# A change to a kernel

A Trainium2 kernel in raw Bass. Each change is traced through the code before it is run; then its result is given, and at the end why.

## The inputs

From the reference program:

~~~python
D_MODEL = 1024
BATCH = 1
SEQ = 128
DEPTH = 2
DEC_BATCH = 1
DEC_SEQ = 256
PAST_LEN = 128
GRID_W = 64
N_Q_HEADS = 8
N_KV_HEADS = 2
GQA_GROUP = N_Q_HEADS // N_KV_HEADS
HEAD_DIM = 64
AXIS_DIM = HEAD_DIM // 2
ATTN_WIDTH = N_Q_HEADS * HEAD_DIM
KV_WIDTH = N_KV_HEADS * HEAD_DIM
ROPE_THETA = 10000.0
Q_BLOCK = 128
HGRN_HEADS = 4
HGRN_K = 128
HGRN_V = 128
HGRN_WIDTH = HGRN_HEADS * HGRN_K
HGRN_CHUNK = 64
N_EXPERTS = 16
N_GROUPS = 4
EXPERTS_PER_GROUP = N_EXPERTS // N_GROUPS
TOP_K = 2
D_FF = 512
EPS = 1e-6
IN_WIDTHS = (ATTN_WIDTH, KV_WIDTH, KV_WIDTH, HGRN_WIDTH, HGRN_WIDTH, HGRN_WIDTH, HGRN_WIDTH, HGRN_WIDTH, D_MODEL, D_MODEL)
IN_COLS = ATTN_WIDTH + 2 * KV_WIDTH + 5 * HGRN_WIDTH + 2 * D_MODEL
kernel_name = 'hybrid_gqa_hgrn2_moe_diffusion_step'
F32 = jnp.float32
_drawn_inputs = setup_inputs
def setup_inputs(seed: int = 0) -> dict:
    key = jax.random.key(seed)
    ks = jax.random.split(key, 32)
    def nrm(k, shape, scale=1.0):
        return jax.random.normal(k, shape, F32) * scale
    return {
        'x_prompt': nrm(ks[0], (BATCH, SEQ, D_MODEL)),
        'x_sample': nrm(ks[1], (DEC_BATCH, DEC_SEQ, D_MODEL)),
        'cache_k': nrm(ks[2], (DEC_BATCH, DEPTH, N_KV_HEADS, PAST_LEN, HEAD_DIM)),
        'cache_v': nrm(ks[3], (DEC_BATCH, DEPTH, N_KV_HEADS, PAST_LEN, HEAD_DIM)),
        'state_fwd': nrm(ks[4], (DEC_BATCH, DEPTH, HGRN_HEADS, HGRN_K, HGRN_V), 0.5),
        'state_bwd': nrm(ks[5], (DEC_BATCH, DEPTH, HGRN_HEADS, HGRN_K, HGRN_V), 0.5),
        'c': nrm(ks[6], (DEC_BATCH, D_MODEL)),
        'c_ctx': nrm(ks[7], (D_MODEL,)),
        'norm1_w': 1.0 + nrm(ks[8], (DEPTH, D_MODEL), 0.02),
        'norm2_w': 1.0 + nrm(ks[9], (DEPTH, D_MODEL), 0.02),
        'w_mod': nrm(ks[10], (DEPTH, D_MODEL, 6 * D_MODEL), 0.5 * D_MODEL ** -0.5),
        'b_mod': nrm(ks[11], (DEPTH, 6 * D_MODEL), 0.02),
        'w_in': nrm(ks[12], (DEPTH, D_MODEL, IN_COLS), D_MODEL ** -0.5),
        'q_norm_w': 1.0 + nrm(ks[13], (DEPTH, HEAD_DIM), 0.02),
        'k_norm_w': 1.0 + nrm(ks[14], (DEPTH, HEAD_DIM), 0.02),
        'hgrn_lb_fwd': 1.0 + nrm(ks[15], (DEPTH, HGRN_WIDTH), 0.1),
        'hgrn_lb_bwd': 1.0 + nrm(ks[16], (DEPTH, HGRN_WIDTH), 0.1),
        'hgrn_norm_w': 1.0 + nrm(ks[17], (DEPTH, HGRN_V), 0.02),
        'w_br_attn': nrm(ks[18], (DEPTH, ATTN_WIDTH, D_MODEL), ATTN_WIDTH ** -0.5),
        'w_br_hgrn': nrm(ks[19], (DEPTH, HGRN_WIDTH, D_MODEL), HGRN_WIDTH ** -0.5),
        'w_out': nrm(ks[20], (DEPTH, D_MODEL, D_MODEL), D_MODEL ** -0.5),
        'w_router': nrm(ks[21], (D_MODEL, N_EXPERTS), D_MODEL ** -0.5),
        'b_router': nrm(ks[22], (N_EXPERTS,), 0.01),
        'w_exp_gate': nrm(ks[23], (DEPTH, N_EXPERTS, D_MODEL, D_FF), D_MODEL ** -0.5),
        'w_exp_up': nrm(ks[24], (DEPTH, N_EXPERTS, D_MODEL, D_FF), D_MODEL ** -0.5),
        'w_exp_down': nrm(ks[25], (DEPTH, N_EXPERTS, D_FF, D_MODEL), D_FF ** -0.5),
    }
def setup_inputs(seed=0):
    import zlib
    import numpy as np
    out = dict(_drawn_inputs(seed))
    spreads = {}
    factors = {'cache_k': 3.142,
     'state_fwd': 8.0,
     'state_bwd': 8.0,
     'norm1_w': 2.798,
     'q_norm_w': 8.0,
     'k_norm_w': 2.86,
     'hgrn_norm_w': 4.239}
    for name, (base, spread) in spreads.items():
        noise = np.random.default_rng([zlib.crc32(name.encode()), seed]).standard_normal(out[name].shape)
        drawn = base * np.exp(spread * noise) if base else spread * noise
        out[name] = __import__('jax').numpy.asarray(drawn.astype(out[name].dtype))
    for name, factor in factors.items():
        out[name] = (out[name] * factor).astype(out[name].dtype)
    return out
~~~

## The kernel

This version passes the check below. Parts that the changes do not touch are left out, as marked.

~~~python
from contextlib import ExitStack
import numpy as np
import concourse.bass as bass
from concourse import mybir
F32 = mybir.dt.float32
I32 = mybir.dt.int32
U8 = mybir.dt.uint8
ALU = mybir.AluOpType
ACT = mybir.ActivationFunctionType
AX = mybir.AxisListType
P = 128
D = 1024
KC = D // P
NT = 3
# ... lines 15 to 17 left out
HH, HK = 4, 128
SEG = HH * NT
# ... lines 20 to 30 left out
MODS = 12
MOD_FIRST = 4
MOD_BEHIND = {"hq": 4, "ff": 6, "fb": 8, "i": 10}
MOD_LEV = 12
MOD_LATE = 20
MIX_UNITS = [[("mod", m) for m in range(MOD_FIRST)]
             + [("q", 0), ("kv", 0)]
             + [u for kind, m in MOD_BEHIND.items() for u in ((kind, 0), ("mod", m), ("mod", m + 1))]
             + [("g", 0), ("ga", 0), ("ga", 1)] + [("mod", m) for m in range(MOD_LEV, MOD_LATE)]
             + [("wba", 0), ("gh", 0), ("gh", 1), ("wbh", 0), ("wo", 0), ("wo", 1)]
             + [("mod", m) for m in range(MOD_LATE, DEPTH * MODS)]]
MIX_UNITS += [[u for u in MIX_UNITS[0] if u[0] != "mod"]] * (DEPTH - 1)
MIX_SLOTS = 4
NU = [len(u) for u in MIX_UNITS]
UNIT_NO = [{u: n for n, u in enumerate(units)} for units in MIX_UNITS]
LAST_GROUP = {"q": NT - 1, "kv": NT - 1, "hq": HH - 1, "ff": HH - 1, "fb": HH - 1, "i": NT - 1, "g": NT - 1,
              "wba": KC - 1, "wbh": KC - 1}
def last_group(unit):
    kind, i = unit
    if kind == "mod":
        return unit
    if kind in ("ga", "gh"):
# ... lines 53 to 57 left out
COL0 = {("q", 0): 0, ("kv", 0): 512, ("hq", 0): 768, ("ff", 0): 1280, ("fb", 0): 1792, ("i", 0): 2304,
        ("g", 0): 2816, ("ga", 0): 3328, ("ga", 1): 3840, ("gh", 0): 4352, ("gh", 1): 4864}
def mod_groups(first, last):
    return [(kind, m + i) for m in range(first, last, 2) for kind in ("mod", "ms") for i in range(2)]
GROUPS = [[("mod", m) for m in range(MOD_FIRST)]
          + [("q", t) for t in range(NT)] + [("kv", t) for t in range(NT)]
          + [g for kind, m in MOD_BEHIND.items()
             for g in [(kind, i) for i in range(NT if kind == "i" else HH)] + mod_groups(m, m + 2)]
          + [("g", t) for t in range(NT)] + [("ga", j) for j in range(KC)] + mod_groups(MOD_LEV, MOD_LATE)
          + [("wba", j) for j in range(KC)]
          + [(k, j) for j in range(KC) for k in ("gh", "wbh")]
          + [("wo", n) for n in range(2 * NT)] + mod_groups(MOD_LATE, DEPTH * MODS)]
GROUPS += [[g for g in GROUPS[0] if g[0] not in ("mod", "ms")]] * (DEPTH - 1)
ALL_GROUPS = [(L, g) for L in range(DEPTH) for g in GROUPS[L]]
GROUP_NO = {lg: n for n, lg in enumerate(ALL_GROUPS)}
ATT_STEPS = 4 * NT
# ... lines 74 to 81 stand in the diff
Y0 = 16 * (MAX_EXTRA * BLK // P) // 3
V0 = 3
C_ID, C_TRI, C_ONE, C_IOTA, C_E64, C_OB, C_BEFORE, C_COS, C_SIN, C_SEL = 0, 128, 256, 384, 448, 464, 480, 496, 624, 752
NCONST = 784
def shape_constants():
# ... lines 87 to 100 left out
    ang = np.concatenate([ar, ar, ac, ac], 1)
    sign = np.tile(np.repeat([-1.0, 1.0], 16), 2).astype(np.float32)
    for t in range(2):
        c[:, C_COS + HD * t:C_COS + HD * (t + 1)] = np.cos(ang[t * P:(t + 1) * P])
# ... lines 105 to 116 stand in the diff
    mod_scr = nc.dram_tensor("mod_scr", [DEPTH, 2, 6 * D], F32, kind="Internal").ap()
    y_scr = nc.dram_tensor("y_scr", [YROWS, D], F32, kind="Internal").ap()
    with ExitStack() as ctx:
        def sb(name, shape, dt=F32):
# ... lines 121 to 129 left out
        gen = sb("gen", [P, 9240])
        const = sb("const", [P, NCONST])
        masks = sb("masks", [P, LEV_STEPS, P], U8)
# ... lines 133 to 144 left out
        dec = sb("dec", [P, 2, SEG])
# ... lines 146 to 154 left out
        S = ring[:, 4:6, :].rearrange("p a b -> p (a b)")
# ... lines 156 to 162 left out
        PT = S[:, 7168:7936].rearrange("p (u k) -> p u k", u=2)
        AT = S[:, 1536:3072].rearrange("p (s t) -> p s t", s=SEG)
        E = [S[:, 3072:4608], S[:, 4608:6144]]
        orow = E[1].rearrange("p (t c) -> p t c", t=NT)
# ... lines 167 to 172 stand in the diff
        kg = [gen[:, 1536:3072], gen[:, 3072:4608]]
        Cflat = [gen[:, 4608:6156], gen[:, 6156:7704]]
        Cs = [c.rearrange("p (s t) -> p s t", s=SEG) for c in Cflat]
        v_rows = gen[:, 7704:9240].rearrange("p (t c) -> p t c", t=NT)
        recT = qh.rearrange("p (h t) -> p h t", h=HH)
        kdT = [c[:, 0:1024].rearrange("p (b c) -> p b c", b=2) for c in Cflat]
        St_out = kg[0][:, 0:1024].rearrange("p (d h v) -> p d h v", d=2, h=HH)
        St2 = kg[1][:, 0:1024].rearrange("p (d h v) -> p d h v", d=2, h=HH)
        mergedT = hrow[:, :, :].rearrange("p t c -> p (t c)").rearrange("p (j t) -> p j t", j=KC)
        gs = E[0][:, 0:768].rearrange("p (b t) -> p b t", b=2)
        wo_tmp = W[0][:, 0:1024].rearrange("p (b c) -> p b c", b=2)
        off = [0]
        def g(n):
            off[0] += n
            assert off[0] <= 9240 - 512 * (DEPTH * MODS - MOD_LATE)
# ... lines 188 to 210 left out
        masks32 = S[:, 0:LEV_STEPS * P].bitcast(I32)
# ... lines 212 to 261 left out
        at_outv = sem("at_outv")
# ... lines 263 to 266 left out
        C_ready = sem("C_ready")
# ... lines 268 to 270 left out
        lv_D = sem("lv_D")
        lv_E = sem("lv_E")
        lv_W = sem("lv_W")
        lv_mm = sem("lv_mm")
        lv_mask = sem("lv_mask")
        fin_D = sem("fin_D")
        fin_E = sem("fin_E")
        fin_W = sem("fin_W")
        kd_T = sem("kd_T")
        kd_Tv = sem("kd_Tv")
# ... lines 281 to 364 left out
        def _(sp):
# ... lines 366 to 373 left out
            def unit(L, name):
                s = UNIT_NO[L][name] % MIX_SLOTS
                kind, i = name
                dst = ring[:, s, :].rearrange("p (k n) -> p k n", k=KC)
                if kind == "mod":
                    c0 = 512 * (i % MODS)
                    src = a["w_mod"][i // MODS].rearrange("(k p) n -> p k n", p=P)[:, :, c0:c0 + 512]
                elif kind == "wba" or kind == "wbh":
                    dst = ring[:, s, :].rearrange("p (k n) -> p k n", k=4)
                    src = a["w_br_attn" if kind == "wba" else "w_br_hgrn"][L].rearrange("(k p) n -> p k n", p=P)
                elif kind == "wo":
                    src = a["w_out"][L].rearrange("(k p) n -> p k n", p=P)[:, :, 512 * i:512 * (i + 1)]
                else:
                    width = 256 if kind == "kv" else 512
                    c0 = COL0[name]
                    dst = dst[:, :, 0:width]
                    src = a["w_in"][L].rearrange("(k p) n -> p k n", p=P)[:, :, c0:c0 + width]
                sp.dma_start(dst, src).then_inc(landed[s], 16)
            def expert(L, e, s0, part):
                if part < 2:
                    src = a[("w_exp_gate", "w_exp_up")[part]][L, e, :, :].rearrange("(k p) n -> p k n", p=P)
                    dst = ring[:, s0 + part, :].rearrange("p (k n) -> p k n", k=KC)
                else:
                    src = a["w_exp_down"][L, e, :, :].rearrange("(k p) n -> p k n", p=P)
                    dst = ring[:, s0 + part, :].rearrange("p (k n) -> p k n", k=4)
                return sp.dma_start(dst, src).then_inc(landed[s0 + part], 16)
# ... lines 400 to 446 left out
        def _(pool):
# ... lines 448 to 452 left out
            def load_norm(L, which):
                src = a[("norm1_w", "norm2_w")[which]][L:L + 1, :]
                pool.dma_start(nw[:, :], src.broadcast_to([P, D])).then_inc(nw_in, 16)
            def load_mod(L, v, dst, s):
                for cnd in range(2):
                    src = mod_scr[L, cnd:cnd + 1, v * D:(v + 1) * D]
                    pool.dma_start(modb[:, dst, cnd, :], src.broadcast_to([P, D])).then_inc(s, 16)
# ... lines 460 to 470 left out
            for n, (dst, name, w) in enumerate(((qnw, "q_norm_w", HD), (knw, "k_norm_w", HD), (hnw, "hgrn_norm_w", HK))):
                for L in range(DEPTH):
                    pool.dma_start(dst[:, L, :], a[name][L:L + 1, :].broadcast_to([P, w])).then_inc(small_in, 16)
            pool.dma_start(wr[:, :, :], a["w_router"].rearrange("(k p) e -> p k e", p=P)).then_inc(small_in, 16)
            pool.dma_start(br[:, :], a["b_router"].rearrange("(a e) -> a e", a=1).broadcast_to([P, NE])).then_inc(small_in, 16)
            pool.dma_start(masks32, a["masks"]).then_inc(small_in, 16)
            for L in range(DEPTH):
# ... lines 478 to 484 left out
                for d, n in enumerate(("state_fwd", "state_bwd")):
                    pool.dma_start(St[:, d, :, :], a[n][0, L].rearrange("h k v -> k h v")).then_inc(ctx_in, 16)
                load_norm(L, 1)
                for n in range(2 * NT):
# ... lines 489 to 498 left out
                    if t > 0:
# ... lines 500 to 509 left out
                                                      bc(sin[:, :, b, :], [P, heads, 2, 16], 1), ALU.mult)
                        link(last)
                        last = pool.tensor_tensor(x, A, B, ALU.add)
                    if not isq:
# ... lines 514 to 542 stand in the diff
                    pool.wait_ge(mod_stored[b], mods_stored(MOD_LATE if L == 0 else DEPTH * MODS))
                load_mod(L, 2, 2, gate_in)
                pool.wait_ge(group, gno(L, ("wba", KC - 1)) + 1)
                pool.wait_ge(o_mm, NT * (L + 1))
# ... lines 547 to 565 left out
        def _(act):
# ... lines 567 to 572 left out
            for i, r in enumerate(range(NE * BLK, YROWS, P)):
# ... lines 574 to 578 left out
            act.activation(lbe[:, 1:3, :], lbe[:, 1:3, :], ACT.Exp).then_inc(lb_ready, 1)
# ... lines 580 to 582 left out
            def mod_copy(m):
                ps = sync_group(0, ("mod", m))
                if 2 <= m < MOD_FIRST + 2:
                    act.wait_ge(mod_bc, min(m - 1, MOD_FIRST))
                elif MOD_FIRST + 2 <= m < MOD_LATE:
                    act.wait_ge(mod_stored[m % 2], mods_stored(m - m % 2))
                act.copy(mod_parts(m), ps).then_inc(mod_evac, 1)
            def mod_store(m):
                ps = sync_group(0, ("ms", m))
                act.copy(mod_parts(m)[0:32, :], ps[0:32, :]).then_inc(ms_evac, 1)
                act.wait_ge(ms_evac, m - MOD_FIRST + 1)
                for cnd in range(2):
                    dst = mod_scr[m // MODS, cnd:cnd + 1, 512 * (m % MODS):512 * (m % MODS + 1)]
                    act.dma_start(dst, mod_parts(m)[16 * cnd:16 * cnd + 1, :]).then_inc(mod_stored[m % 2], 16)
            def mods_behind(L, kind):
                if L == 0:
                    m = MOD_BEHIND[kind]
                    mod_copy(m)
                    mod_copy(m + 1)
                    mod_store(m)
                    mod_store(m + 1)
            def norm(L, which):
                for t in range(NT):
# ... lines 606 to 612 left out
                    elif t == 0:
# ... lines 614 to 616 left out
                if L == 0 and which == 1:
                    mod_copy(MOD_LATE)
                    mod_copy(MOD_LATE + 1)
# ... lines 620 to 623 left out
            def att(L, k):
                if k < ATT_STEPS:
                    nk = P if k % NT == 0 else 3 * P
                    c0 = 80 + 8 * (k % 2)
                    act.wait_ge(at_max, ATT_STEPS * L + k + 1)
                    if k >= 2:
                        act.wait_ge(at_PT, ATT_STEPS * L + k - 1)
                    for u in range(2):
                        act.activation(prob[:, k % 2, u, 0:nk], bank[2 + u][:, 0:nk], ACT.Exp,
                                       bias=stat[:, c0 + 2 + u:c0 + 3 + u], scale=float(HD) ** -0.5,
                                       accum_out=stat[:, c0 + 4 + u:c0 + 5 + u]).then_inc(at_exp, 1)
                if 1 <= k <= ATT_STEPS:
                    nk = P if (k - 1) % NT == 0 else 3 * P
                    act.wait_ge(at_PT, ATT_STEPS * L + k)
                    if k >= 2:
# ... lines 639 to 647 stand in the diff
                        mod_copy(m)
                norm(L, 0)
                for h in range(HH - 1):
                    sync_group(L, ("hq", h))
                    act.activation(qh[:, h * TOK:(h + 1) * TOK], bank[gno(L, ("hq", h)) % 2][:, 0:TOK],
# ... lines 653 to 662 left out
                act.activation(qh[:, (HH - 1) * TOK:HH * TOK], ps[:, 0:TOK], ACT.Sigmoid).then_inc(sig_done, 1)
# ... lines 664 to 667 left out
                for d, kind in enumerate(("ff", "fb")):
                    for h in range(HH):
                        ps = sync_group(L, (kind, h))
                        act.activation(kg[d][:, h * TOK:(h + 1) * TOK], ps[:, 0:TOK],
# ... lines 672 to 677 left out
                    else:
                        act.wait_ge(C_ready, 2 * L + 1)
                    act.activation(scratch, kg[d], ACT.Ln).then_inc(ln_done, 1)
# ... lines 681 to 684 left out
                mods_behind(L, "i")
                for t in range(NT):
                    ps = sync_group(L, ("g", t))
# ... lines 688 to 721 stand in the diff
                    act.dma_start(dst, St_out[:, d, :, :]).then_inc(st_stored, 16)
                for t in range(NT):
                    act.wait_ge(o_mm, NT * L + t + 1)
                    act.activation(E[0][:, t * 512:(t + 1) * 512], bank[O_BANK[t]], ACT.Square).then_inc(o_sq, 1)
# ... lines 726 to 735 left out
                if L == 0:
                    mod_store(MOD_LATE)
                    mod_store(MOD_LATE + 1)
                    mod_copy(MOD_LATE + 2)
                act.wait_ge(rt_T, L + 1)
                act.activation(sc, bank[3][:, 0:NT * NE], ACT.Sigmoid).then_inc(rt_sc, 1)
                if L == 0:
                    mod_copy(MOD_LATE + 3)
                    mod_store(MOD_LATE + 2)
                    mod_store(MOD_LATE + 3)
# ... lines 746 to 778 left out
        def _(dve):
# ... lines 780 to 811 left out
            link(dve.tensor_tensor(lbT[:, 1].rearrange("p d h -> p (d h)"), lbe[:, 0, :], lbe[:, 1, :], ALU.subtract))
            link(dve.tensor_scalar(omT[:, :, :, :].rearrange("p l d h -> p (l d h)"),
                                   lbT[:, :, :, :].rearrange("p l d h -> p (l d h)"), -1.0, 1.0, ALU.mult, ALU.add))
            def norm_scale(n):
                dve.wait_ge(mods_in, 16 * 4 * n)
                dve.wait_ge(nw_in, 16 * (n + 1))
                for cnd in range(2):
                    ins = dve.scalar_tensor_tensor(modb[:, 1, cnd, :], modb[:, 1, cnd, :], 1.0, nw[:, :],
                                                   ALU.add, ALU.mult)
                link(ins)
            def norm(L, which):
# ... lines 823 to 826 left out
                dve.tensor_scalar(stat[:, 0:NT], stat[:, 0:NT], 1.0 / D, EPS, ALU.mult, ALU.add).then_inc(ms_done, 1)
                dve.wait_ge(rstd_done, n + 1)
                for t in range(NT):
# ... lines 830 to 832 left out
                    dve.tensor_tensor(hrow[:, t, :], hrow[:, t, :], modb[:, 0, cnd, :], ALU.add).then_inc(h_ready, 1)
# ... lines 834 to 837 left out
            def att(L, k):
                if k < ATT_STEPS:
                    nk = P if k % NT == 0 else 3 * P
                    c0 = 80 + 8 * (k % 2)
                    dve.wait_ge(at_scores, ATT_STEPS * L + k + 1)
# ... lines 843 to 845 left out
                    dve.wait_ge(at_exp, 2 * (ATT_STEPS * L + k + 1))
# ... lines 847 to 851 left out
                if 1 <= k <= ATT_STEPS:
                    nk = P if (k - 1) % NT == 0 else 3 * P
                    dve.wait_ge(at_PT, ATT_STEPS * L + k)
                    if k >= 2:
                        dve.wait_ge(at_out, ATT_STEPS * L + k - 1)
                    dve.tensor_copy(PT[:, 0, 0:nk], bank[4][:, 0:nk]).then_inc(at_PTv, 1)
                if k >= 2:
                    r, t = (k - 2) // NT, (k - 2) % NT
                    dve.wait_ge(at_out, ATT_STEPS * L + k - 1)
# ... lines 861 to 880 stand in the diff
                        u = NT * s + t
                        dve.wait_ge(lv_mm, LEV_TILES * L + u + 1)
                        if u >= NT:
                            dve.wait_ge(lv_mask, LEV_TILES * L + u - 2)
                        A4 = AT.rearrange("p (h t) c -> p h t c", h=HH)[:, :, t, :]
                        dve.copy_predicated(A4, bc(masks[:, s, :], [P, HH, P], 1),
# ... lines 887 to 890 left out
                dve.tensor_tensor(mergedT[:, j, :], ps[:, 0:TOK], mergedT[:, j, :], ALU.mult).then_inc(wba_done, 1)
            def fin(L, i, dst, src):
                dve.wait_ge(fin_E, 4 * L + i + 1)
# ... lines 894 to 899 stand in the diff
                dve.wait_ge(mod_bc, m + 1)
                cut = slice(512 * (m % 2), 512 * (m % 2 + 1))
                for cnd in range(2):
                    ps, dst = bank[2 + 2 * (m % 3) + cnd], modb[:, m // 2, cnd, cut]
                    if m < 2:
                        ins = dve.tensor_copy(dst, ps)
                    else:
                        ins = dve.scalar_tensor_tensor(dst, ps, 1.0, nw[:, cut], ALU.add, ALU.mult)
# ... lines 908 to 911 left out
            for L in range(DEPTH):
                norm(L, 0)
                if L == 0:
                    dve.wait_ge(small_in, SMALL_LOADS)
                    dve.tensor_copy(masks[:, :, :].rearrange("p s t -> p (s t)"), masks32).then_inc(masks_ready, 1)
                    dve.wait_ge(masks_ready, 1)
                for d in range(2):
                    dve.memset(Cs[d][:, :, 0:1], 0.0)
                for n in range(2 * NT):
                    isq, t = n < NT, n % NT
                    heads = NQ if isq else NKV
                    ps = sync_group(L, ("q" if isq else "kv", t))
# ... lines 924 to 932 left out
                    link(dve.tensor_reduce(ms, sq, AX.X, ALU.add))
                    dve.tensor_scalar(ms, ms, 1.0 / HD, EPS, ALU.mult, ALU.add).then_inc(qk_ms, 1)
                def hq(h):
                    ps = sync_group(L, ("hq", h))
                    dve.wait_ge(sig_done, (HH + NT) * L + h + 1)
                    x = qh[:, h * TOK:(h + 1) * TOK]
# ... lines 939 to 948 left out
                for d, kind in enumerate(("ff", "fb")):
                    for h in range(HH):
                        dve.wait_ge(f_sig, 2 * HH * L + HH * d + h + 1)
                        x = kg[d][:, h * TOK:(h + 1) * TOK]
                        dve.tensor_scalar(x, x, omT[:, L, d, h:h + 1], lbT[:, L, d, h:h + 1], ALU.mult,
                                          ALU.add).then_inc(f_done, 1)
                        att(L, ATT_AT[(kind, h)])
                    dve.wait_ge(ln_done, 2 * L + d + 1)
                    for s in range(SEG):
                        dve.tensor_tensor_scan(Cs[d][:, s, 1:129], ones, scratch[:, s * P:(s + 1) * P], 0.0,
                                               ALU.mult, ALU.add)
                    dve.tensor_scalar(kg[d], kg[d], -1.0, 1.0, ALU.mult, ALU.add).then_inc(C_ready, 1)
# ... lines 961 to 965 left out
                    dve.tensor_tensor(sg[:, t, :], ps, sg[:, t, :], ALU.mult).then_inc(sg_mul, 1)
                    if ("g", t) in ATT_AT:
                        att(L, ATT_AT[("g", t)])
# ... lines 969 to 984 stand in the diff
                    dve.tensor_copy(St_out[:, d, :, :], bank[b].rearrange("p (h v) -> p h v", h=HH)).then_inc(st_ready, 1)
                dve.wait_ge(ctx_in, 16 * 5 * (L + 1))
                for d, b, t in ((0, 3, 1), (1, 5, 2)):
                    dve.wait_ge(st_mm, 4 * L + 3 + d)
                    for h in range(HH):
                        ins = dve.scalar_tensor_tensor(St2[:, d, h, :], St[:, d, h, :], dec[:, d, h * NT + t:h * NT + t + 1],
                                                       bank[b][:, h * P:(h + 1) * P], ALU.mult, ALU.add)
                    ins.then_inc(st_ready, 1)
                wba(L, 3)
                for t in range(NT):
                    dve.wait_ge(o_sq, NT * L + t + 1)
                    ms = stat[:, 64 + 4 * t:68 + 4 * t]
                    link(dve.tensor_reduce(ms, E[0][:, t * 512:(t + 1) * 512].rearrange("p (h v) -> p h v", h=HH),
                                           AX.X, ALU.add))
                    dve.tensor_scalar(ms, ms, 1.0 / HK, EPS, ALU.mult, ALU.add).then_inc(o_ms, 1)
# ... lines 1000 to 1010 left out
                for j in range(KC):
# ... lines 1012 to 1015 left out
                    dve.tensor_tensor(mergedT[:, j, :], mergedT[:, j, :], gs[:, j % 2, :], ALU.add).then_inc(merged, 1)
                dve.wait_ge(gate_in, 16 * (4 * L + 2))
                for n in range(2 * NT):
# ... lines 1019 to 1024 left out
                    dve.tensor_tensor(x, x, wo_tmp[:, n % 2, :], ALU.add).then_inc(x_mid, 1)
                norm(L, 1)
                def one_hot(dst, where, done):
                    for t in range(NT):
                        ins = dve.tensor_scalar(dst[:, t, :], iota, where[:, t:t + 1] if len(where.shape) == 2
                                                else where[:, t, :], None, ALU.is_equal)
                    ins.then_inc(done, 1)
                def xT_view(dst):
# ... lines 1033 to 1070 left out
                dve.tensor_tensor(selm, oh0, oh1, ALU.add).then_inc(rt_sel, 1)
# ... lines 1072 to 1107 left out
                with dve.Fori(0, NE // 2) as p:
                    for j in range(2):
# ... lines 1110 to 1125 left out
                        with dve.If(more > 0):
                            with dve.Fori(0, more):
                                b = dve.snap(further)
                                dve.tensor_scalar(pv, pv, -float(BLK), None, ALU.add).then_inc(v_dve, 1)
# ... lines 1130 to 1147 left out
                for t in range(NT):
# ... lines 1149 to 1153 left out
                    dve.tensor_tensor(xs[:, t, :], xs[:, t, :], y0, ALU.add).then_inc(x_done, 1)
        @block.tensor
        def _(pe):
# ... lines 1157 to 1175 left out
            def mod(m):
                w = unit_in(0, ("mod", m))
                ps = start_group(0, ("mod", m))
                if m == 0:
                    pe.wait_ge(layer_in, 16 * DEPTH)
                for k in range(KC // 4):
                    for q in range(4):
                        pe.matmul(ps[32 * q:32 * q + 32, :], cst[:, 2 * q + k, :, :].rearrange("p c r -> p (c r)"),
                                  w[:, 2 * q + k, :], start=(k == 0), stop=(k == 1 and q > 0))
                for j in range(4):
                    r = 4 * (m % MODS) + j
                    ins = pe.matmul(ps[0:32, P * j:P * (j + 1)], ident[:, r:r + 1].broadcast_to([P, 32]),
                                    brow[:, m // MODS, :], start=False, stop=(j == 3))
                finish_group(ins)
# ... lines 1190 to 1232 left out
            def att(L, k):
                if k < ATT_STEPS:
                    r, t = k // NT, k % NT
                    k0, nk = (0, P) if t == 0 else (P, 3 * P)
                    if k >= 1:
                        pe.wait_ge(at_exp, 2 * (ATT_STEPS * L + k))
# ... lines 1239 to 1242 left out
                if 1 <= k <= ATT_STEPS:
                    nb = 1 if (k - 1) % NT == 0 else 3
                    pe.wait_ge(at_prob, ATT_STEPS * L + k)
                    if k >= 2:
                        pe.wait_ge(at_PTv, ATT_STEPS * L + k - 1)
                        pe.wait_ge(at_PTa, ATT_STEPS * L + k - 1)
# ... lines 1249 to 1252 left out
                if k >= 2:
# ... lines 1254 to 1256 left out
                    pe.wait_ge(at_PTv, ATT_STEPS * L + kk + 1)
                    pe.wait_ge(at_PTa, ATT_STEPS * L + kk + 1)
                    if kk >= 1:
                        pe.wait_ge(at_outv, ATT_STEPS * L + kk)
                    g0 = HD * (r // 2)
                    for u in range(2):
                        for i, b in enumerate(blocks):
# ... lines 1264 to 1266 left out
            def lev(L, s):
                pe.wait_ge(lv_W, LEV_STEPS * L + s + 1)
                for t in range(NT):
                    u = NT * s + t
                    if u >= 4:
# ... lines 1272 to 1284 stand in the diff
                    ins = transpose(bank[2 + i][:, P * h:P * (h + 1)], E[d][:, c:c + P])
                ins.then_inc(kd_T, 1)
            def block64(dst_gate, dst_up, x, wg, wu):
                last = []
                for dst, w in ((dst_gate, wg), (dst_up, wu)):
                    if w is None:
                        continue
                    for k in range(KC):
                        for hf in range(2):
                            ins = pe.matmul(dst[64 * hf:64 * hf + 64, 0:256], x[:, k, :], w[:, k, 256 * hf:256 * (hf + 1)],
                                            start=(k == 0), stop=(k == KC - 1))
                    last.append(ins)
                return last[-1]
            def gather64(dst, sel1):
                for t in range(NT):
                    for hf in range(2):
                        ins = pe.matmul(dst[64 * hf:64 * hf + 64, :], sel1[:, t, :], hrow[:, t, 512 * hf:512 * (hf + 1)],
                                        start=(t == 0), stop=(t == NT - 1))
                return ins
            def down64(dst, x, w):
                for k in range(4):
                    for hf in range(2):
                        ins = pe.matmul(dst[64 * hf:64 * hf + 64, :], x[:, k, :], w[:, k, 512 * hf:512 * (hf + 1)],
                                        start=(k == 0), stop=(k == 3))
                return ins
            def turn(dst, src, n):
                for c in range(n):
                    ins = transpose(dst[:, P * c:P * (c + 1)], src[:, P * c:P * (c + 1)])
# ... lines 1313 to 1320 left out
            for L in range(DEPTH):
# ... lines 1322 to 1324 left out
                else:
                    for m in range(MOD_FIRST):
                        mod(m)
# ... lines 1328 to 1334 left out
                w = unit_in(L, ("kv", 0))
                for t in range(NT):
                    rows(L, ("kv", t), w, 256, t)
# ... lines 1338 to 1367 left out
                    mods_behind(L, kind)
                pe.wait_ge(at_outv, ATT_STEPS * (L + 1))
                for j in range(KC):
# ... lines 1371 to 1397 stand in the diff
                            pe.wait_ge(kd_Tv, 4 * (L + 1))
                            for h in range(HH):
                                ins = pe.matmul(bank[b][:, P * h:P * (h + 1)], kdT[d][:, i % 2, P * h:P * (h + 1)],
# ... lines 1401 to 1406 stand in the diff
                            for h in range(HH):
                                sgm = h * NT + t
                                out = bank[O_BANK[t]][:, P * h:P * (h + 1)]
                                ins = pe.matmul(out, AT[:, sgm, :], v_rows[:, t, P * h:P * (h + 1)], start=True,
                                                stop=(t == 0))
                                if t > 0:
                                    s_f, s_b = (St, St2) if t == 1 else (St2, St)
                                    pe.matmul(out, W[1][:, sgm * P:(sgm + 1) * P], s_f[:, 0, h, :], start=False, stop=False)
                                    ins = pe.matmul(out, W[0][:, sgm * P:(sgm + 1) * P], s_b[:, 1, h, :], start=False,
# ... lines 1416 to 1439 left out
                if L == 0:
                    mod(MOD_LATE)
                    mod(MOD_LATE + 1)
# ... lines 1443 to 1446 left out
                if L == 0:
                    mod_sum(MOD_LATE)
                    mod_sum(MOD_LATE + 1)
                    mod(MOD_LATE + 2)
# ... lines 1451 to 1520 left out
def kernel(**inputs):
# ... lines 1522 to 1532 left out
    consts, masks = shape_constants()
# ... lines 1534 to 1539 left out
~~~

## The check

Each version is built for the chip and then run in the instruction-level simulator with its race detector on. The run must end, and the outputs must be finite and agree with the reference within bounds. A version can fail by a data race, a semaphore race, a deadlock, NaN or inf, wrong values, a read of memory that it has not written, or a refusal by the build. The simulator fills memory that was never written with NaN and refuses most reads of bytes that still belong to an earlier tile.

## Change 1, to the kernel above

~~~diff
--- before.py
+++ after.py
@@ -74,8 +74,7 @@
 ATT_AT = {g: k for k, g in enumerate([("hq", 3)] + [("ff", h) for h in range(HH)] + [("fb", h) for h in range(HH)]
                                      + [("i", t) for t in range(NT)] + [("g", 0), ("g", 1)])}
 NLEV = 7
-LEV_STEPS = 2 * NLEV + 1
-LEV_AT = {g: k for k, g in enumerate([("ga", j) for j in range(KC)] + [("mod", m) for m in range(MOD_LEV, MOD_LATE - 1)])}
+LEV_STEPS = NLEV + 1
 LEV_TILES = LEV_STEPS * NT
 O_BANK = (6, 7, 2)
 SMALL_LOADS = 16 * 9
@@ -105,12 +104,10 @@
         c[:, C_SIN + HD * t:C_SIN + HD * (t + 1)] = np.sin(ang[t * P:(t + 1) * P]) * sign
     masks = np.zeros((P, LEV_STEPS, P), np.int32)
     s, t = np.arange(P)[:, None], np.arange(P)[None, :]
+    masks[:, 0] = s == t
     for lev in range(NLEV):
         m = 64 >> lev
-        same = (s // (2 * m)) == (t // (2 * m))
-        masks[:, 2 * lev] = same & (s % (2 * m) < m) & (t % (2 * m) >= m)
-        masks[:, 2 * lev + 1] = same & (s % (2 * m) >= m) & (t % (2 * m) < m)
-    masks[:, 2 * NLEV] = s == t
+        masks[:, lev + 1] = ((s // (2 * m)) == (t // (2 * m))) & ((s // m) != (t // m))
     return c, masks.reshape(P, -1)
 def build(nc, a, o):
     y_prompt, y_sample, new_k, new_v, new_sf, new_sb = o
@@ -167,6 +164,7 @@
         MB = modb[:, 0:2].rearrange("p a b c -> p (a b c)")
         attnT = MB[:, 0:1536].rearrange("p (r t) -> p r t", r=4)
         W = [S[:, 6144:7680], MB[:, 1536:3072]]
+        LR = (E, W)
         St = MB[:, 3072:4096].rearrange("p (d h v) -> p d h v", d=2, h=HH)
         scratch = W[1]
         qh = gen[:, 0:1536]
@@ -514,29 +512,31 @@
                         link(last)
                         last = pool.tensor_scalar(Kd[:, t, :, 1, :], x, 1.0, None, ALU.mult)
                     last.then_inc(qk_ready, 1)
+                pool.wait_ge(at_outv, ATT_STEPS * (L + 1))
+                pool.wait_ge(C_ready, 2 * (L + 1))
+                for s in range(1, LEV_STEPS):
+                    m = 64 >> (s - 1)
+                    if s >= 2:
+                        pool.wait_ge(lv_mm, LEV_TILES * L + NT * (s - 1))
+                    base, mid = [], []
+                    for d in range(2):
+                        base.append(Cs[d][:, :, 1 - d:129 - d].rearrange("p s (b u m) -> p s b u m", u=2, m=m))
+                        mids = Cs[d][:, :, m:m + 128 - 2 * m + 1:2 * m] if m < 64 else Cs[d][:, :, 64:65]
+                        mid.append(mids.unsqueeze(3).broadcast_to([P, SEG, 64 // m, m]))
+                    left, right = (x.rearrange("p (s b u m) -> p s b u m", s=SEG, u=2, m=m) for x in LR[s % 2])
+                    pool.tensor_tensor(left[:, :, :, 0, :], mid[0], base[0][:, :, :, 0, :], ALU.subtract)
+                    pool.tensor_tensor(left[:, :, :, 1, :], base[1][:, :, :, 1, :], mid[1], ALU.subtract).then_inc(lv_D, 1)
+                    pool.tensor_tensor(right[:, :, :, 0, :], mid[1], base[1][:, :, :, 0, :], ALU.subtract)
+                    pool.tensor_tensor(right[:, :, :, 1, :], base[0][:, :, :, 1, :], mid[0], ALU.subtract).then_inc(lv_D, 1)
+                for d, dst in ((0, E[0]), (1, W[0])):
+                    pool.wait_ge(lv_mm, LEV_TILES * L + NT * (LEV_STEPS - 1 + d))
+                    end = Cs[d][:, :, 128:129].broadcast_to([P, SEG, P])
+                    pool.tensor_tensor(dst.rearrange("p (s t) -> p s t", s=SEG), end, Cs[d][:, :, 1 - d:129 - d],
+                                       ALU.subtract).then_inc(fin_D, 1)
                 for t in range(NT):
                     pool.wait_ge(sg_mul, NT * L + t + 1)
                     s4 = sg[:, t, :].rearrange("p (h v) -> p h v", h=HH)
                     pool.tensor_tensor(s4, s4, bc(hnw[:, L, :], [P, HH, HK], 1), ALU.mult).then_inc(sg_ready, 1)
-                pool.wait_ge(at_outv, ATT_STEPS * (L + 1))
-                for s in range(2 * NLEV):
-                    m, d = 64 >> (s // 2), s % 2
-                    pool.wait_ge(C_ready, 2 * L + d + 1)
-                    if s >= 2:
-                        pool.wait_ge(lv_W, LEV_STEPS * L + s - 1)
-                    base = Cs[d][:, :, 1 - d:129 - d].rearrange("p s (b u m) -> p s b u m", u=2, m=m)
-                    mid = Cs[d][:, :, m:m + 128 - 2 * m + 1:2 * m] if m < 64 else Cs[d][:, :, 64:65]
-                    mid = mid.unsqueeze(3).broadcast_to([P, SEG, 64 // m, m])
-                    out = E[d].rearrange("p (s b u m) -> p s b u m", s=SEG, u=2, m=m)
-                    pool.tensor_tensor(out[:, :, :, 0, :], mid, base[:, :, :, 0, :], ALU.subtract)
-                    pool.tensor_tensor(out[:, :, :, 1, :], base[:, :, :, 1, :], mid, ALU.subtract).then_inc(lv_D, 1)
-                pool.wait_ge(lv_W, LEV_STEPS * (L + 1))
-                for d, dst in ((0, E[0]), (1, W[0])):
-                    if d == 1:
-                        pool.wait_ge(lv_mm, LEV_TILES * (L + 1))
-                    end = Cs[d][:, :, 128:129].broadcast_to([P, SEG, P])
-                    pool.tensor_tensor(dst.rearrange("p (s t) -> p s t", s=SEG), end, Cs[d][:, :, 1 - d:129 - d],
-                                       ALU.subtract).then_inc(fin_D, 1)
                 for t in range(NT):
                     mean_root(o_ms, NT * L + t + 1, 64 + 4 * t, HH, o_rstd)
                 for b in range(2):
@@ -639,9 +639,11 @@
                         act.wait_ge(at_out, ATT_STEPS * L + k - 1)
                     act.copy(PT[:, 1, 0:nk], bank[5][:, 0:nk]).then_inc(at_PTa, 1)
             def lev(L, s):
-                if s < 2 * NLEV:
-                    act.wait_ge(lv_D, 2 * NLEV * L + s + 1)
-                    act.activation(E[s % 2], E[s % 2], ACT.Exp).then_inc(lv_E, 1)
+                if s < LEV_STEPS:
+                    for side in range(2):
+                        act.wait_ge(lv_D, 2 * (NLEV * L + s - 1) + side + 1)
+                        x = LR[s % 2][side]
+                        act.activation(x, x, ACT.Exp).then_inc(lv_E, 1)
             for L in range(DEPTH):
                 if L == 0:
                     for m in range(MOD_FIRST):
@@ -688,34 +690,27 @@
                     act.activation(sg[:, t, :], ps, ACT.Sigmoid).then_inc(sig_done, 1)
                     if ("g", t) in ATT_AT:
                         att(L, ATT_AT[("g", t)])
-                lev(L, 0)
-                lev(L, 1)
                 for j in range(KC):
                     ps = sync_group(L, ("ga", j))
                     act.activation(mergedT[:, j, :], ps[:, 0:TOK], ACT.Sigmoid).then_inc(ga_ready, 1)
-                    lev(L, LEV_AT[("ga", j)] + 2)
-                if L == 0:
-                    for m in range(MOD_LEV, MOD_LATE, 2):
-                        for i in range(2):
-                            mod_copy(m + i)
-                            if ("mod", m + i) in LEV_AT:
-                                lev(L, LEV_AT[("mod", m + i)] + 2)
-                        mod_store(m)
-                        mod_store(m + 1)
-                else:
-                    for s in range(KC + 2, LEV_STEPS):
-                        lev(L, s)
-                act.wait_ge(lv_mm, LEV_TILES * L + NT * 14)
-                act.activation(W[1].rearrange("p (s t) -> p s t", s=SEG), Cs[0][:, :, 1:129], ACT.Exp)
+                    lev(L, j + 1)
+                act.wait_ge(lv_mm, LEV_TILES * L + NT * (LEV_STEPS - 1))
+                act.activation(E[1].rearrange("p (s t) -> p s t", s=SEG), Cs[1][:, :, 0:128], ACT.Exp)
                 for d in range(2):
                     ins = act.activation(dec[:, d, :], Cs[d][:, :, 128], ACT.Exp)
                 ins.then_inc(fin_E, 1)
                 act.wait_ge(fin_D, 2 * L + 1)
                 act.activation(E[0], E[0], ACT.Exp).then_inc(fin_E, 1)
+                act.wait_ge(lv_mm, LEV_TILES * (L + 1))
+                act.activation(W[1].rearrange("p (s t) -> p s t", s=SEG), Cs[0][:, :, 1:129], ACT.Exp).then_inc(fin_E, 1)
                 act.wait_ge(fin_D, 2 * L + 2)
                 act.activation(W[0], W[0], ACT.Exp).then_inc(fin_E, 1)
-                act.wait_ge(lv_W, LEV_STEPS * (L + 1))
-                act.activation(E[1].rearrange("p (s t) -> p s t", s=SEG), Cs[1][:, :, 0:128], ACT.Exp).then_inc(fin_E, 1)
+                if L == 0:
+                    for m in range(MOD_LEV, MOD_LATE, 2):
+                        mod_copy(m)
+                        mod_copy(m + 1)
+                        mod_store(m)
+                        mod_store(m + 1)
                 act.wait_ge(st_ready, 4 * L + 2)
                 for d in range(2):
                     dst = (new_sf, new_sb)[d][0, L].rearrange("h k v -> k h v")
@@ -861,20 +856,19 @@
                     dve.tensor_copy(attnT[:, r, t * P:(t + 1) * P], bank[6][:, 0:P]).then_inc(at_outv, 1)
             def lev(L, s):
                 lev_mask(L, s - 2)
-                if s < LEV_STEPS:
-                    if s >= 2:
-                        dve.wait_ge(lv_mm, LEV_TILES * L + NT * (s - 1))
-                    if s < 2 * NLEV:
-                        m, d = 64 >> (s // 2), s % 2
-                        dve.wait_ge(lv_E, 2 * NLEV * L + s + 1)
-                        Wv, Ev, qv, kv = (x.rearrange("p (s b u m) -> p s b u m", s=SEG, u=2, m=m)
-                                          for x in (W[d], E[d], qh, kg[d]))
-                        for u in range(2):
-                            src = kv if u == d else qv
-                            ins = dve.tensor_tensor(Wv[:, :, :, u, :], src[:, :, :, u, :], Ev[:, :, :, u, :], ALU.mult)
-                    else:
-                        ins = dve.tensor_tensor(W[0], kg[0], kg[1], ALU.add)
-                    ins.then_inc(lv_W, 1)
+                if s == 0:
+                    dve.wait_ge(C_ready, 2 * (L + 1))
+                    dve.tensor_tensor(LR[0][0], kg[0], kg[1], ALU.add).then_inc(lv_W, 1)
+                elif s < LEV_STEPS:
+                    m = 64 >> (s - 1)
+                    left, right = LR[s % 2]
+                    dve.wait_ge(lv_E, 2 * (NLEV * L + s - 1) + 1)
+                    for u in range(2):
+                        x, k = (v.rearrange("p (s b u m) -> p s b u m", s=SEG, u=2, m=m)[:, :, :, u, :]
+                                for v in (left, kg[u]))
+                        dve.tensor_tensor(x, x, k, ALU.mult)
+                    dve.wait_ge(lv_E, 2 * (NLEV * L + s - 1) + 2)
+                    dve.tensor_tensor(right, right, qh, ALU.mult).then_inc(lv_W, 1)
             def lev_mask(L, s):
                 if s >= 0:
                     for t in range(NT):
@@ -894,6 +888,7 @@
                 dve.tensor_tensor(dst, dst, src, ALU.mult).then_inc(fin_W, 1)
             def kd_evac(L, i):
                 dve.wait_ge(kd_T, 4 * L + i + 1)
+                dve.wait_ge(fin_E, 4 * L + 3 + i // 2)
                 dve.tensor_copy(kdT[i // 2][:, i % 2, :], bank[2 + i]).then_inc(kd_Tv, 1)
             dve.wait_ge(nw_in, 16)
             for m in range(MOD_FIRST):
@@ -969,16 +964,14 @@
                 dve.wait_ge(kv_stored, 16 * 2 * (L + 1))
                 for s in range(LEV_STEPS + 2):
                     lev(L, s)
-                fin(L, 0, W[1], qh)
+                fin(L, 0, E[1], kg[1])
                 fin(L, 1, E[0], kg[0])
                 wba(L, 0)
-                fin(L, 2, W[0], qh)
-                fin(L, 3, E[1], kg[1])
-                kd_evac(L, 0)
-                kd_evac(L, 1)
+                for i in range(4):
+                    kd_evac(L, i)
                 wba(L, 1)
-                kd_evac(L, 2)
-                kd_evac(L, 3)
+                fin(L, 2, W[1], qh)
+                fin(L, 3, W[0], qh)
                 wba(L, 2)
                 for i, (d, b) in enumerate(((0, 2), (1, 4))):
                     dve.wait_ge(st_mm, 4 * L + i + 1)
@@ -1272,13 +1265,13 @@
                         pe.wait_ge(lv_mask, LEV_TILES * L + u - 3)
                     for h in range(HH):
                         c = (h * NT + t) * P
-                        lhs = W[s % 2][:, c:c + P]
-                        rhs = lhs if s < 2 * NLEV else qh[:, c:c + P]
+                        lhs = LR[s % 2][0][:, c:c + P]
+                        rhs = (LR[s % 2][1] if s > 0 else qh)[:, c:c + P]
                         ins = pe.matmul(bank[2 + u % 4][:, P * h:P * (h + 1)], lhs, rhs, start=True, stop=True)
                     ins.then_inc(lv_mm, 1)
             def kd(L, i):
                 d, t = i // 2, ((0, 1), (0, 2))[i // 2][i % 2]
-                pe.wait_ge(fin_W, 4 * L + (2 if d == 0 else 4))
+                pe.wait_ge(fin_W, 4 * L + 2)
                 pe.wait_ge(lv_mask, LEV_TILES * (L + 1))
                 for h in range(HH):
                     c = (h * NT + t) * P
@@ -1371,27 +1364,19 @@
                     if j % 4 == 0:
                         w = unit_in(L, ("ga", j // 4))
                     cols(L, ("ga", j), w, P * (j % 4), hT, KC)
-                    lev(L, LEV_AT[("ga", j)])
+                    lev(L, j)
                 if L == 0:
                     for m in range(MOD_LEV, MOD_LATE, 2):
-                        for i in range(2):
-                            mod(m + i)
-                            if ("mod", m + i) in LEV_AT:
-                                lev(L, LEV_AT[("mod", m + i)])
+                        mod(m)
+                        mod(m + 1)
                         mod_sum(m)
                         mod_sum(m + 1)
-                else:
-                    for s in range(KC, LEV_STEPS):
-                        lev(L, s)
                 w = unit_in(L, ("wba", 0))
                 for j in range(KC):
                     cols(L, ("wba", j), w, P * j, attnT, 4)
-                    if j == 0:
-                        kd(L, 0)
-                        kd(L, 1)
                     if j == 1:
-                        kd(L, 2)
-                        kd(L, 3)
+                        for i in range(4):
+                            kd(L, i)
                     if j == 2:
                         pe.wait_ge(vrow_ready, NT * (L + 1))
                         for d, b, i, t in ((0, 2, 0, 0), (1, 4, 2, 0), (0, 3, 1, 1), (1, 5, 3, 2)):
@@ -1401,6 +1386,7 @@
                                                 v_rows[:, t, P * h:P * (h + 1)], start=True, stop=True)
                             ins.then_inc(st_mm, 1)
                     if j == 3:
+                        pe.wait_ge(fin_W, 4 * (L + 1))
                         for t in range(NT):
                             if t > 0:
                                 pe.wait_ge(st_ready, 4 * (L + 1))
~~~

### Trace

1. The diff, hunk by hunk.
 - `LEV_STEPS` goes from 15 to 8, so `LEV_TILES` goes from 45 to 24; `LEV_AT` is removed.
 - The masks become one diagonal plus seven two-sided masks.
 - `LR = (E, W)` is a new alias.
 - Pool: the level loop covers s=1..7, writes `left` and `right`, and increments `lv_D` twice per level. The `fin_D` waits change, and the `sg_ready` loop moves behind them.
 - ACT: each level has two exps. The final exps are reordered and the mod copies come after them.
 - DVE: `lev` is rewritten, `kd_evac` gains a `fin_E` wait, and the `fin` order changes.
 - PE: operands come from `LR`, `kd` waits for `fin_W` 4L+2, all four `kd` run at j=1, and a `fin_W` wait is added at j=3.

2. Is the algebra the same? Before, d=0 gave k0·exp(mid-base) on half 0 and q·exp(base-mid) on half 1; d=1 gave k1·exp(base-mid) on half 1 and q·exp(mid-base) on half 0. Now `left` holds k0·exp(mid0-base0) and k1·exp(base1-mid1). `right` holds exp(mid1-base1) on half 0 and exp(base0-mid0) on half 1, both times `qh`. With s on half 0 and t on half 1 the product is the forward term, and with s on half 1 and t on half 0 it is the backward term. The mask `(s // m) != (t // m)` inside one 2m block selects exactly those two. Same-half products use factors of the same bounded kind and are not copied. The values match.

3. Is every element of AT written? The diagonal and the splits 64,32,...,1 cover each (s,t) pair once. The union is the full 128x128, as it was with 15 masks. `masks32` shrinks to 1024 columns, equal to the 8·128 columns of the input.

4. Slices of `mid`. For m=1, `1:128:2` gives 64 columns; for m=32, `32:97:64` gives 2; m=64 takes column 64. These equal 64//m, and a half of `left` is [P,12,64/m,m]. The shapes agree, all in SBUF, which Pool may access.

5. Semaphore counts. `lv_D` rises 14 per layer. ACT waits for 14L+1 and 14L+2 at s=1, 7 and 8 at s=4 for L=0, and 13 and 14 at s=7. `lv_E` rises by the same 14, and DVE waits for the matching numbers. ACT calls `lev(L, j + 1)` for 1..8, and 8 is skipped by the guard. `lv_W` rises 8 per layer: s=0 once, s=1..7 once each. `lv_mm` rises 24. All totals match.

6. Reuse of the pairs. s=0 uses E[0] with `qh`; s=1 uses W; s=2 uses E. Pool at s=2 waits for `lv_mm` 3, which is all of level 0. At s=3 it waits for 6, all of level 1. At s=7 it waits for 18, level 5, the previous user of W. DVE's own accesses to that pair precede the matmuls through `lv_W`. The first two halves of `left` share one increment on the later instruction of the same queue. Closed.

7. First writes of the pairs. Pool writes W at s=1 after `at_outv` 12(L+1) and `C_ready` 2(L+1). W[0] overlaps PT (columns 7168 to 7680), whose last reader precedes the last `at_outv`. W[1] is `scratch`, last read by the second scan, before `C_ready`. DVE writes E[0] at s=0 after its own last `at_outv` copy and `kv_stored`.
 Pool's W[0] write no longer follows `kv_stored`, which formerly stood before DVE's W writes. Does a stored row live in 6144:7168? The allocation lines and the store are left out, so this stays a risk without a printed fault.

8. PE bank rotation. Tile u uses bank 2+u%4. For u=4 PE needs `lv_mask` 1, and DVE's `lev(2)` masks level 0 before it waits for level 2's exps. For u=8 it needs 5, supplied by `lev(3)` masking level 1, for which u=3..5 are already issued. The last, u=23, needs 20, supplied during mask(6) at DVE's `lev(8)`. That call precedes `lev(9)` in a range of 10, so all 24 tiles are masked. No cycle.

9. Final factors. E is last read at s=6, and `lv_mm` 21 ends it. ACT writes E[1] and Pool writes E[0] behind 21. W is last read at s=7; ACT's W[1] and Pool's W[0] wait for 24. `fin_E` meanings: 1 is E[1] and `dec`, 2 is E[0], 3 is W[1], 4 is W[0]. DVE `fin(0)` takes E[1] at 1, `fin(1)` E[0] at 2, `fin(2)` W[1] at 3, `fin(3)` W[0] at 4. Each agrees; the Trainium skill's PSUM page states that the ScalarE queue is strict FIFO, which supports the shared increment for E[1] and `dec`.

10. `kdT[d]` lies over `Cflat[d]`. Can DVE overwrite Cs while it is still read? For d=0 the last readers are Pool's `end` subtraction (before `fin_E` 2) and ACT's W[1] exp (`fin_E` 3); `kd_evac` waits for 4L+3. For d=1 the last is Pool's W[0] subtraction, before `fin_E` 4, and `kd_evac` waits for 4L+4. The added wait closes both.

11. `kd` on PE reads E[0] and E[1] only, which `fin(0)` and `fin(1)` finish, so 4L+2 is the right count. Banks 2..5 are free after `lv_mask` 24(L+1). W[0] and W[1] enter at j=3 behind `fin_W` 4(L+1). St_out and St2 overwrite kg after DVE's own fins.

12. Deadlock across wba. PE issues wba0, wba1, kd0..3, wba2, states, wba3, then waits for `fin_W`. DVE does fin0, fin1, wba0, four evacuations, wba1, fin2, fin3, wba2, states. wba2 needs wba0 evacuated and wba3 needs wba1; both come earlier. `kd_evac` needs `fin_E` 4, hence `lv_mm` 24 and Pool's second `fin_D`; neither needs PE work beyond level 7. ACT's mod copies follow its fins, which need only level 7, issued before PE's mods. No cycle.

13. Pool's `sg` loop needs `sg_mul`, completed before DVE enters the levels. The printed waits show no user of `sg_ready` inside the levels. The location of `mod_parts` is left out, but mods still precede wba on PE.

14. Forecast. No printed line yields a certain fault. The riskiest new accesses are the `kdT` overwrite of Cs, closed by `dve.wait_ge(fin_E, 4 * L + 3 + i // 2)`, and Pool's first W[0] write, closed against PT by `at_outv` and open only towards the hidden kv store. A pass is expected, with a race as the main alternative.

Verdict before the run: it passes the check (chance of passing: 79 in 100).

### Result

The version passed the check. It also gave the right result on a Trainium2 chip.

## Why change 1 passed

A near version failed with a data race:

~~~text
RaceCondition: Single-core race (core 0)
WRITE(gen) without proper synchronization with prior op READ(gen) which is Activation instruction #372, but this WRITE is only synchronized with Activation instructions through #371.
Prior Instruction I-1571 : ACT Activation wait:S[lv_mm]>=48 out=[dt.float32@modb_set+1536:[[6144, 128], [1, 1536]]] in=[dt.float32@gen_set+4609:[[9240, 128], [129, 12], [1, 128]], 0, 1, 0] func=ActivationFunctionType.Exp  update:S[fin_E]++1
Current Instruction I-3223 : DVE TensorCopy wait:S[kd_T]>=5 out=[dt.float32@gen_set+4608:[[9240, 128], [1, 512]]] in=[dt.float32@pS_set:[[1024, 128], [1, 512]]]  update:S[kd_Tv]++1
~~~

From that version to this one:

~~~diff
--- before.py
+++ after.py
@@ -889,4 +889,5 @@
             def kd_evac(L, i):
                 dve.wait_ge(kd_T, 4 * L + i + 1)
+                dve.wait_ge(fin_E, 4 * L + 3 + i // 2)
                 dve.tensor_copy(kdT[i // 2][:, i % 2, :], bank[2 + i]).then_inc(kd_Tv, 1)
             dve.wait_ge(nw_in, 16)
~~~

The version most easily breaks where `kdT[i // 2]` lies on `Cflat`: DVE copies transposed data over `Cs`, which ACT still reads for its last factors. The new order puts `W[1]`, made from `Cs[0][:, :, 1:129]`, third in `fin_E`, while `kd` on PE waits only for `4 * L + 2`. `kd_T` therefore says nothing about the third exp. `dve.wait_ge(fin_E, 4 * L + 3 + i // 2)` supplies the order: 4L+3 covers the `W[1]` exp for d=0, and 4L+4 covers Pool's `W[0]` subtraction from `Cs[1]`, since ACT waits for `fin_D` first.

The near version lacks that line. Its message names the pair in layer 1: the ACT read at gen+4609 behind `lv_mm` >= 48 (24·2), and the DVE write at gen+4608 behind `kd_T` >= 5 (4+0+1). DVE was ordered with ACT only through #371, likely the `E[0]` exp that `fin(L, 1, ...)` awaited; #372 is the next one. In layer 0 the mod copies behind the exps likely order the pair through PE (not run separately).

The kernel before the change evacuated `kdT` only after all four `fin` calls, so `fin_E` 4L+4 already covered it. The rule, from the message, is that an overwrite must be ordered after every earlier read; the numbers come from the code.

The trace in hindsight. The forecast was right. Step 10 decided it: it named the last readers, Pool's `end` subtraction and ACT's `W[1]` exp for `Cs[0]` and Pool's `W[0]` subtraction for `Cs[1]`, and matched the two buffers to `fin_E` 4L+3 and 4L+4, the line whose absence gives the near version's race. Recounted, 24 tiles per layer, 14 `lv_D` and `lv_E` increments, and 21 and 24 as the ends of E and W all hold. Step 7 left open whether the hidden kv store reads what Pool's first `W[0]` write covers; the pass shows the checker found no race there, and the chip gave a right result. Step 13 rests on left-out lines for `mod_parts` and for uses of `sg_ready`.

To carry over. When the order of final factors changes and a later copy lands on their source buffer, list every reader of that buffer on every engine and check that the copy waits for the last one, not only for the data it copies.
